# A change to a kernel

A Trainium2 kernel in Tile. Each change is traced through the code before it is run; then its result is given, and at the end why.

## The inputs

From the reference program:

~~~python
D_MODEL = 1024
BATCH = 1
SEQ = 2048
DEPTH = 1
EPS = 1e-6
NEG_INF = -1e30
A_HEADS = 8
A_HEAD_DIM = 64
A_WIDTH = A_HEADS * A_HEAD_DIM
DILATED_PATTERNS = ((128, 1), (512, 4), (2048, 16))
A_BLOCK = 64
REL_BUCKETS = 32
REL_MAX_DISTANCE = 1024
B_HEADS = 8
B_Q_LORA = 256
B_KV_LORA = 128
B_QK_NOPE = 64
B_QK_ROPE = 32
B_V_DIM = 64
B_WIDTH = B_HEADS * B_V_DIM
ROPE_THETA = 10000.0
B_Q_BLOCK = 128
MIX_WIDTH = A_WIDTH + B_WIDTH
IN_PROJ_WIDTH = 3 * A_WIDTH + B_Q_LORA + B_KV_LORA + B_QK_ROPE
N_GROUPS = 4
EXPERTS_PER_GROUP = 8
N_EXPERTS = N_GROUPS * EXPERTS_PER_GROUP
TOP_K_IN_GROUP = 2
EXPERT_FF = 256
MOE_BLOCK = 128
kernel_name = "hymba_dilated_mla_hmoe_encoder"
_drawn_inputs = setup_inputs
def setup_inputs(seed: int = 0) -> dict:
    key = jax.random.key(seed)
    ks = jax.random.split(key, 24)
    f32 = jnp.float32
    nrm = lambda k, shape, fan_in: jax.random.normal(k, shape, f32) * (fan_in ** -0.5)
    gain = lambda k, shape: 1.0 + 0.02 * jax.random.normal(k, shape, f32)
    return {
        "x": jax.random.normal(ks[0], (BATCH, SEQ, D_MODEL), f32),
        "g_attn_norm": gain(ks[1], (DEPTH, D_MODEL)),
        "w_in": nrm(ks[2], (DEPTH, D_MODEL, IN_PROJ_WIDTH), D_MODEL),
        "rel_bias": 0.5 * jax.random.normal(ks[3], (REL_BUCKETS, A_HEADS), f32),
        "g_q_latent": gain(ks[4], (DEPTH, B_Q_LORA)),
        "w_q_up": nrm(ks[5], (DEPTH, B_Q_LORA, B_HEADS * (B_QK_NOPE + B_QK_ROPE)), B_Q_LORA),
        "g_kv_latent": gain(ks[6], (DEPTH, B_KV_LORA)),
        "w_kv_up": nrm(ks[7], (DEPTH, B_KV_LORA, B_HEADS * (B_QK_NOPE + B_V_DIM)), B_KV_LORA),
        "g_out_a": gain(ks[8], (DEPTH, A_WIDTH)),
        "g_out_b": gain(ks[9], (DEPTH, B_WIDTH)),
        "w_out": nrm(ks[10], (DEPTH, MIX_WIDTH, D_MODEL), MIX_WIDTH),
        "g_ffn_norm": gain(ks[11], (DEPTH, D_MODEL)),
        "w_router_group": nrm(ks[12], (DEPTH, D_MODEL, N_GROUPS), D_MODEL),
        "b_router_group": 0.01 * jax.random.normal(ks[13], (DEPTH, N_GROUPS), f32),
        "w_router_expert": nrm(ks[14], (DEPTH, D_MODEL, N_EXPERTS), D_MODEL),
        "b_router_expert": 0.01 * jax.random.normal(ks[15], (DEPTH, N_EXPERTS), f32),
        "w_gate": nrm(ks[16], (DEPTH, N_EXPERTS, D_MODEL, EXPERT_FF), D_MODEL),
        "w_up": nrm(ks[17], (DEPTH, N_EXPERTS, D_MODEL, EXPERT_FF), D_MODEL),
        "w_down": nrm(ks[18], (DEPTH, N_EXPERTS, EXPERT_FF, D_MODEL), EXPERT_FF),
        "g_final": gain(ks[19], (D_MODEL,)),
    }
def setup_inputs(seed=0):
    import zlib
    import numpy as np
    out = dict(_drawn_inputs(seed))
    spreads = {}
    factors = {'g_q_latent': 3.161,
     'g_out_a': 3.303,
     'g_out_b': 3.027,
     'g_ffn_norm': 2.773,
     'b_router_group': 5.816,
     'b_router_expert': 6.113,
     'g_final': 2.838}
    for name, (base, spread) in spreads.items():
        noise = np.random.default_rng([zlib.crc32(name.encode()), seed]).standard_normal(out[name].shape)
        drawn = base * np.exp(spread * noise) if base else spread * noise
        out[name] = __import__('jax').numpy.asarray(drawn.astype(out[name].dtype))
    for name, factor in factors.items():
        out[name] = (out[name] * factor).astype(out[name].dtype)
    return out
~~~

## The kernel

This version passes the check below. Parts that the changes do not touch are left out, as marked.

~~~python
import math
from contextlib import ExitStack
from itertools import chain
import numpy as np
import concourse.bass as bass
import concourse.tile as tile
from concourse import mybir
from concourse.ap import dram_disjoint_views
from concourse.masks import make_identity
F32 = mybir.dt.float32
F32R = mybir.dt.float32r
F16 = mybir.dt.float16
# ... lines 13 to 17 left out
PSUM = bass.MemoryType.PSUM
S, D = 2048, 1024
# ... lines 20 to 28 left out
class K:
# ... lines 30 to 49 left out
    def consts(self, ctx):
# ... lines 51 to 55 left out
        self.vbs = self.cp.tile([128, 2], F32, name="vb_scale")
# ... lines 57 to 63 left out
    def phase1(self):
# ... lines 65 to 67 left out
        with ExitStack() as ctx:
            hp = ctx.enter_context(tc.tile_pool(name="hT", bufs=1))
            c3 = ExitStack()
            rawp = c3.enter_context(tc.tile_pool(name="p1raw", bufs=2, side="right"))
            sm = ctx.enter_context(tc.tile_pool(name="p1sm", bufs=2))
            ev = ctx.enter_context(tc.tile_pool(name="p1ev", bufs=2))
            hT = [hp.tile([128, 8, S], F32R, name="hT_hi"), hp.tile([128, 8, S], F32R, name="hT_lo")]
# ... lines 75 to 81 left out
            def load_raw(cols):
                t = rawp.tile([128, 2048], F32, name="raw")
# ... lines 84 to 90 left out
            pt = ctx.enter_context(tc.tile_pool(name="p1pt", bufs=2, space=PSUM))
            pm = ctx.enter_context(tc.tile_pool(name="p1pm", bufs=4, space=PSUM))
            c1, c4 = ExitStack(), ExitStack()
            cev = c4.enter_context(tc.tile_pool(name="p1cev", bufs=2, side="right"))
            xp = c1.enter_context(tc.tile_pool(name="p1x", bufs=2))
# ... lines 96 to 106 left out
            for h in range(2):
                r = rawp.tile([128, 2048], F32, name="raw")
# ... lines 109 to 117 left out
                self.rsqrt(sm, ss[:, 1:2], ss[:, 0:1], 1, 1.0 / D, "rs")
                return ss[:, 1:2]
            def scale_x(c, rs):
                nc.vector.scalar_tensor_tensor(xns[c], xts[c], rs, gb, op0=ALU.mult, op1=ALU.mult)
                if c + 2 < NT:
                    load_x(c + 2)
            def stage_a(c):
                scale_x(c, norm_x(c))
            def stage_b(c):
                xn = xns.pop(c)
                for q in range(2):
                    ps = pt.tile([128, 4, 128], F32, name="pT")
                    for j in range(4):
                        nc.tensor.transpose(ps[:, j], xn[:, (4 * q + j) * 128:(4 * q + j + 1) * 128], self.ident)
                    sl = (slice(None), slice(4 * q, 4 * q + 4), slice(c * 128, c * 128 + 128))
                    nc.scalar.activation(hT[0][sl], ps, AF.Copy)
                    nc.vector.tensor_sub(hT[1][sl], ps, hT[0][sl])
            def stage_c(c):
                ps = pm.tile([128, 512], F32, name="pm")
                n = 0
                for a, b in ((0, 0), (1, 0), (0, 1)):
                    for j in range(8):
                        nc.tensor.matmul(ps[:, :416], hT[a][:, j, c * 128:c * 128 + 128], wcv[b][:, j],
                                         start=(n == 0), stop=(n == 23))
                        n += 1
                cj = cev.tile([128, 256], BF16, name="c_junk")
                nc.scalar.activation(cj, ps[:, 0:256], AF.Square, accum_out=self.css[:, 0, c:c + 1])
                nc.scalar.activation(cj[:, 0:128], ps[:, 256:384], AF.Square, accum_out=self.css[:, 1, c:c + 1])
                cs = cev.tile([128, 416], F32, name="c_sb")
                nc.scalar.activation(cs, ps[:, :416], AF.Copy)
                t = cev.tile([128, 4, 16], F32, name="c_rope")
                x1, x2, co, si = cs[:, 384:400], cs[:, 400:416], rope[:, 0, c], rope[:, 1, c]
                for i, (u, v) in enumerate(((x1, co), (x2, si), (x1, si), (x2, co))):
                    nc.gpsimd.tensor_mul(t[:, i], u, v)
                nc.gpsimd.tensor_sub(x1, t[:, 0], t[:, 1])
                nc.gpsimd.tensor_add(x2, t[:, 2], t[:, 3])
                nc.sync.dma_start(dr["c"][c], cs)
            def split_c(h):
                split(wcv[0][:, 4 * h:4 * h + 4], wcv[1][:, 4 * h:4 * h + 4], wraw[h])
            stage_a(0)
            split_c(0)
            stage_b(0)
            split_c(1)
            stage_a(1)
            rs = norm_x(2)
            stage_c(0)
            stage_b(1)
            scale_x(2, rs)
            jobs = [("v", g) for g in range(2)] + [("qk", g) for g in range(4)]
            raws = {}
            ws = {}
            sps = {}
            def fetch(i):
                kind, g = jobs[i]
                raws[i] = load_raw([(1024 + 256 * g, 256)] if kind == "v" else
                                   [(128 * g, 128), (512 + 128 * g, 128)])
            def split_job(i):
                if i % 2 == 0:
                    if 0 not in sps:
                        sps[0] = [sps["pool"].tile([128, 2048], F32R, name="w_hi"),
                                  sps["pool"].tile([128, 2048], F32R, name="w_lo")]
                    w = sps[0]
                else:
                    w = [t[:, :2048] for t in wc]
                kind, g = jobs[i]
                r = raws.pop(i)
                if kind == "v":
                    split(w[0], w[1], r)
                else:
                    for q in range(2):
                        src = r.rearrange("p (j q h n) -> p j q h n", j=8, q=2, h=2)[:, :, q]
                        dst = [t.rearrange("p (j h q n) -> p j h q n", j=8, h=2, q=2)[:, :, :, q] for t in w]
                        split(dst[0], dst[1], src)
                ws[i] = [t.rearrange("p (j n) -> p j n", j=8) for t in w]
            def vscale():
                am = sm.tile([128, 4], F32, name="vmax")
                for i in range(2):
                    nc.scalar.activation(hT[0][:, :, 1792:], raws[i].rearrange("p (j n) -> p j n", j=8), AF.Square, accum_out=am[:, i:i + 1])
                    yield
                nc.vector.tensor_reduce(am[:, 2:3], gb, axis=AX.X, op=ALU.max, apply_absolute_value=True)
# ... lines 198 to 216 stand in the diff
                    sps["pool"] = c3.enter_context(tc.tile_pool(name="p1split", bufs=1))
                    split_job(0)
                if c:
                    stage_c(c)
            c4.close()
            css2 = self.css.rearrange("p a c -> p (a c)")
            nc.vector.tensor_scalar(self.css[:, 0], self.css[:, 0], 0.5, None, op0=ALU.mult)
            self.rsqrt(sm, css2, css2, 2 * NT, 1.0 / 128, "rq")
            vts = [ev.tile([128, 4, VW], F16, name=f"v_sb{i}", bufs=1) for i in range(2)]
            for t in vts:
                nc.vector.memset(t, 1.0)
            for i, (kind, g) in enumerate(jobs):
                w = ws.pop(i)
                if i == 2:
                    vc = self.v_copies()
                if i == len(jobs) - 1:
                    c3.close()
                    self.pre3()
                if i + 1 < len(jobs):
                    split_job(i + 1)
                if i + 2 < len(jobs):
                    fetch(i + 2)
                if kind == "v":
                    for c in range(NT):
                        ps = pm.tile([128, 512], F32, name="pm")
                        n = 0
                        for a, b in PASS:
                            for j in range(8):
                                nc.tensor.matmul(ps[:, :256], hT[a][:, j, c * 128:c * 128 + 128], w[b][:, j],
                                                 start=(n == 0), stop=(n == 23))
                                n += 1
                        vt = vts[c % 2]
                        pv = ps[:, :256].rearrange("p (h n) -> p h n", h=4)
                        nc.scalar.activation(vt[:, :, 0:64], pv, AF.Copy, scale=vsc)
                        nc.vector.scalar_tensor_tensor(vt[:, :, 65:129], pv, vsc, vt[:, :, 0:64],
                                                       op0=ALU.mult, op1=ALU.subtract)
                        nc.sync.dma_start(
                            AP(dr["va"], (c * 128 * 8 + 4 * g) * VW, [[8 * VW, 128], [1, 4 * VW]]),
                            vt.rearrange("p h n -> p (h n)"))
                else:
                    for hh in range(2):
                        for n4 in range(4):
                            ps = pm.tile([128, 512], F32, name="pm")
                            n = 0
                            for a, b in PASS:
                                for j in range(8):
                                    nc.tensor.matmul(ps, w[b][:, j, hh * 128:hh * 128 + 128],
                                                     hT[a][:, j, n4 * 512:n4 * 512 + 512],
                                                     start=(n == 0), stop=(n == 23))
                                    n += 1
                            if i >= 3 or n4 % 2:
                                next(vc, None)
                            qs = [qkp.tile([128, 512], F32R, name=f"qk_sb{t}") for t in range(2)]
                            nc.scalar.activation(qs[0], ps, AF.Copy, scale=sq)
                            nc.vector.scalar_tensor_tensor(qs[1], ps, sq, qs[0], op0=ALU.mult, op1=ALU.subtract)
                            for t in range(2):
                                nc.sync.dma_start(dr["qk"][2 * g + hh, t, :, n4 * 512:n4 * 512 + 512], qs[t].bitcast(F32))
    def pow2_scale(self, sm, psp, am, k, scale, inv_dram=None, inv=None):
        nc = self.nc
        m = sm.tile([128, 8], F32, name="p2")
        ps = psp.tile([128, 4, 128], F32, name="pT")
        nc.tensor.matmul(ps[:, 0, 0:2], self.ones, am[:, 0:2], start=True, stop=True)
        yield
        nc.vector.tensor_copy(m[:, 4:6], ps[:, 0, 0:2])
        nc.vector.tensor_add(m[:, 0:1], m[:, 4:5], m[:, 5:6])
        nc.vector.tensor_mul(m[:, 6:7], am[:, 2:3], am[:, 2:3])
        nc.vector.scalar_tensor_tensor(m[:, 0:1], m[:, 0:1], k, m[:, 6:7], op0=ALU.mult, op1=ALU.mult)
        nc.vector.tensor_scalar(m[:, 1:2], m[:, 0:1], 1e-30, 1e30, op0=ALU.max, op1=ALU.min)
        mi = m.bitcast(I32)
        nc.vector.tensor_scalar(mi[:, 1:2], mi[:, 1:2], 1, None, op0=ALU.logical_shift_right)
        nc.vector.tensor_scalar(mi[:, 1:2], mi[:, 1:2], float(127 << 22), None, op0=ALU.add)
        nc.vector.tensor_single_scalar(mi[:, 2:3], mi[:, 1:2], 0x7F800000, op=ALU.bitwise_and)
        nc.vector.tensor_scalar(scale.bitcast(I32), mi[:, 2:3], -1.0, float((127 + 14 + 127) << 23),
                                op0=ALU.mult, op1=ALU.add)
        dst = mi[:, 3:4] if inv is None else inv.bitcast(I32)
        nc.vector.tensor_scalar(dst, mi[:, 2:3], -float(14 << 23), None, op0=ALU.add)
        if inv_dram is not None:
            nc.sync.dma_start(inv_dram, m[:, 3:4])
        yield
    def v_copies(self):
        nc, dr = self.nc, self.dram
        R = 8 * VW
        va, v1, v1e, v4, v4e = (dr[n] for n in ("va", "v1", "v1e", "v4", "v4e"))
        for c in range(0, 16, 4):
            nc.sync.dma_start(AP(v1, 8 * c * R, [[8 * R, 4], [128 * R, 15], [1, 8 * R]]),
                              AP(va, (128 * c + 4) * R, [[128 * R, 4], [8 * R, 15], [1, 8 * R]]))
            yield
        for e, i0 in enumerate((0, 6, 116, 122)):
            nc.sync.dma_start(AP(v1e, e * 96 * R, [[6 * R, 16], [1, 6 * R]]),
                              AP(va, i0 * R, [[128 * R, 16], [1, 6 * R]]))
            if e % 2:
                yield
        for a in range(4):
            for x in (0, 16):
                nc.sync.dma_start(AP(v4, (a * 32 + x) * R, [[3 * 128 * R, 4], [128 * R, 3], [1, 16 * R]]),
                                  AP(va, (4 * a * 128 + 16 + x) * R, [[128 * R, 4], [32 * R, 3], [1, 16 * R]]))
            yield
        for e, i0 in enumerate((0, 24, 80, 104)):
            nc.sync.dma_start(AP(v4e, e * 96 * R, [[24 * R, 4], [4 * 96 * R, 4], [1, 24 * R]]),
                              AP(va, i0 * R, [[512 * R, 4], [128 * R, 4], [1, 24 * R]]))
            yield
    def vb_scale(self, pool, psp, sm):
        nc, io = self.nc, self.io
        t = pool.tile([128, 2048], F32, name="raw")
        w, g, j = t[:, 0:1024], t[:, 1024:1152], t[:, 1152:1664]
        nc.sync.dma_start(w, io["w_kv_up"][0])
        nc.sync.dma_start(g, AP(io["g_kv_latent"], 0, [[0, 128], [1, 128]]))
        am = self.cp.tile([128, 4], F32, name="vbmax")
        nc.vector.memset(am[:, 1:2], 0.0)
        yield
        nc.scalar.activation(j.rearrange("p (h n) -> p h n", h=8), w.rearrange("p (h n) -> p h n", h=8)[:, :, 64:128],
                             AF.Square, accum_out=am[:, 0:1])
        nc.vector.tensor_reduce(am[:, 2:3], g, axis=AX.X, op=ALU.max, apply_absolute_value=True)
        yield
        yield from self.pow2_scale(sm, psp, am, 128.0, self.vbs[:, 0:1], None, self.vbs[:, 1:2])
    def bias_tables(self, pool, hi, psp):
        nc, io, dr = self.nc, self.io, self.dram
        a = pool.tile([128, 2048], F32, name="raw")
        b = pool.tile([128, 2048], F32, name="raw")
        cols = {"oh1": (0, 713), "oh4": (720, 672), "oh16": (1400, 256)}
        for n, (c, w) in cols.items():
            nc.sync.dma_start(a[:33, c:c + w], io[n])
        rb = a[:33, 1700:1708]
        nc.vector.memset(rb, -1e30)
        nc.sync.dma_start(a[:32, 1700:1708], io["rel_bias"])
        yield
        oh = [hi[:33, i] for i in range(3)]
        for o, (c, w) in zip(oh, cols.values()):
            nc.vector.tensor_copy(o[:, 0:w], a[:33, c:c + w])
        rbh, rbl = hi[:33, 3, 0:8], hi[:33, 3, 16:24]
        nc.vector.tensor_copy(rbh, rb)
        nc.vector.tensor_sub(rbl, rb, rbh)
        yield
        def table(src, n, dst):
            ps = psp.tile([128, 512], F32, name="pT")
            nc.tensor.matmul(ps[:8, :n], rbh, src, start=True, stop=False)
            nc.tensor.matmul(ps[:8, :n], rbl, src, start=False, stop=True)
# ... lines 354 to 372 stand in the diff
        nc, tc, dr = self.nc, self.tc, self.dram
        self.c_pre = ExitStack()
        self.pre = self.c_pre.enter_context(tc.tile_pool(name="p3pre", bufs=1, side="right"))
        self.Qs, self.Ks = {}, {}
        self.t16 = self.pre.tile([128, 8, 128], F32, name="t16")
        self.t1 = self.pre.tile([128, 8, 256], F32, name="t1")
        self.load_qk(0, self.pre)
        nc.sync.dma_start(self.t16, AP(dr["r16"], 0, [[1, 128], [256, 8], [1, 128]]))
        for c in range(16):
            nc.sync.dma_start(self.t1[8 * c:8 * c + 8], AP(dr["t1"], (15 - c) * 16, [[496, 8], [8 * 496, 8], [1, 256]]))
    def pre4(self, step):
        nc, io = self.nc, self.io
        f = lambda t: t[:, 0:1536].rearrange("p (k n) -> p k n", k=2)
        if step == 0:
            self.wq = [f(self.pre.tile([128, S], F32R, name=n)) for n in ("QA16", "KA")]
            self.wqraw = f(self.pre.tile([128, S], F32R, name="KB").bitcast(F32))
            nc.sync.dma_start(self.wqraw, io["w_q_up"][0].rearrange("(k p) n -> p k n", p=128))
            nc.sync.dma_start(self.glat[:, 0:2], io["g_q_latent"][0].rearrange("(k p) -> p k", p=128))
            nc.sync.dma_start(self.glat[:, 2:3], io["g_kv_latent"].rearrange("a p -> p a"))
        else:
            k = step - 1
            g = self.glat[:, k:k + 1]
            nc.scalar.activation(self.wq[0][:, k], self.wqraw[:, k], AF.Copy, scale=g)
            nc.vector.scalar_tensor_tensor(self.wq[1][:, k], self.wqraw[:, k], g, self.wq[0][:, k],
                                           op0=ALU.mult, op1=ALU.subtract)
    def pre_b(self, step):
        nc, io, dr = self.nc, self.io, self.dram
        if step == 0:
            self.raw2 = self.pre.tile([128, 8, 128], F32, name="t16")
            nc.sync.dma_start(self.raw2.rearrange("p h n -> p (h n)"), io["w_kv_up"][0])
        else:
            t = self.pre.tile([128, 8, 256], F32, name="t1").rearrange("p h n -> p (h n)")
            self.cs = t[:, 0:512].rearrange("p (a t n) -> p a t n", a=2, t=NT)
            nc.sync.dma_start(self.cs, io["rope"])
            t = self.pre.tile([128, S], F32R, name="KB").bitcast(F32)
            self.c4 = [t[:, 384 * c:384 * c + 384] for c in range(4)]
            for c in range(4):
                nc.sync.dma_start(self.c4[c], dr["c"][c, :, 0:384])
    def load_qk(self, h, pool):
        nc, dr = self.nc, self.dram
        QA = self.Qs[h, 16] = pool.tile([128, S], F32R, name="QA16")
        for t in range(2):
            nc.sync.dma_start(QA[64 * t:64 * t + 64].bitcast(F32), dr["qk"][h, t, 0:64])
        self.Ks[h] = [pool.tile([128, S], F32R, name=n) for n in ("KA", "KB")]
        for t in range(2):
            for half in range(2):
                nc.sync.dma_start(self.Ks[h][t][64 * half:64 * half + 64].bitcast(F32), dr["qk"][h, t, 64:128])
    def phase3(self):
        nc, tc, io, dr = self.nc, self.tc, self.io, self.dram
        with ExitStack() as ctx:
            q1 = ctx.enter_context(tc.tile_pool(name="p3q", bufs=1))
            wk = ctx.enter_context(tc.tile_pool(name="p3w", bufs=3))
            tp = ctx.enter_context(tc.tile_pool(name="p3tab", bufs=1))
            ot = ctx.enter_context(tc.tile_pool(name="p3o", bufs=1))
            vp = ctx.enter_context(tc.tile_pool(name="p3v", bufs=2))
            psS = ctx.enter_context(tc.tile_pool(name="p3S", bufs=3, space=PSUM))
            psT = ctx.enter_context(tc.tile_pool(name="p3T", bufs=3, space=PSUM))
            psO = ctx.enter_context(tc.tile_pool(name="p3O", bufs=2, space=PSUM))
            Qs, Ks, vs = self.Qs, self.Ks, {}
            def perm_q(h, pat, r):
                if r == 0:
                    Qs[h, pat] = q1.tile([128, S], F32R, name=f"QA{pat}", bufs=1)
                Q, src = Qs[h, pat], Qs[h, 16]
                if pat == 1:
                    nc.scalar.activation(Q.rearrange("p (t c y) -> p t c y", c=16, y=8)[:, 4 * r:4 * r + 4],
                                         src.rearrange("p (c t y) -> p t c y", c=16, y=8)[:, 4 * r:4 * r + 4], AF.Copy)
                else:
                    nc.scalar.activation(
                        Q.rearrange("p (r t a y) -> p r t a y", r=4, t=4, a=4)[:, r],
                        src.rearrange("p (a r t y) -> p r t a y", a=4, r=4, t=4)[:, r], AF.Copy)
            def load_v(p):
                R = 8 * VW
                t = vp.tile([128, 63, 2, VW], F16, name="v")
                f = t.rearrange("p b h n -> p b (h n)")
                def ld(np_, b0, nb, src):
                    nc.sync.dma_start(f[:np_, b0:b0 + nb], AP(src, p * 2 * VW, [[R, np_], [np_ * R, nb], [1, 2 * VW]]))
                vs[p] = t
                ld(128, 0, 16, dr["va"])
                yield
                ld(128, 16, 15, dr["v1"])
                ld(96, 31, 4, dr["v1e"])
                yield
                ld(128, 35, 12, dr["v4"])
# ... lines 456 to 470 left out
            next(vl)
            next(vl)
# ... lines 473 to 517 left out
            def qk(s):
# ... lines 519 to 523 left out
                for w in ws:
                    _, nx, na, _ = geom(pat, w)
# ... lines 526 to 531 left out
            def soft1(s):
# ... lines 533 to 538 left out
                for w in ws:
                    x0, nx, na, nh = geom(pat, w)
                    n = na * nx
                    tb = tab[:, h]
                    out, in0 = sb[:, o:o + n], d["S"][:, o:o + n]
                    if nh == 1:
                        tb = tb[:, ::-1]
                    elif pat == 4:
                        tb = tb.rearrange("p (a x) -> p a x", a=na)[:, :, ::-1][:, :, x0:x0 + nx]
                    else:
                        tb = tb.rearrange("p (a x) -> p a x", a=na)[:, :, x0:x0 + nx]
                    if nh == 2:
                        out, in0 = (t.rearrange("p (a x) -> p a x", a=na) for t in (out, in0))
                    nc.vector.tensor_tensor_reduce(
                        out, in0, tb, scale=-1.0, scalar=1e38, op0=ALU.add, op1=ALU.min,
# ... lines 554 to 556 left out
            def soft2(s):
# ... lines 558 to 563 left out
                _, nx, na, nh = geom(pat, ws[0])
# ... lines 565 to 577 left out
            def trans(s):
# ... lines 579 to 585 left out
                for w in ws:
                    for half in range(geom(pat, w)[3]):
                        vb, nk = vblk(pat, w, half)
                        nc.tensor.transpose(ps[:nk, b], d["P"][:, o:o + nk], self.ident)
                        blocks.append((w, b, vb, nk))
# ... lines 591 to 593 left out
                for _, i, _, nk in blocks:
# ... lines 595 to 601 left out
            def low(s):
                hi, lo, _, runs, ps = state[s]["T"]
                for b0, b1, nk in runs:
                    nc.vector.tensor_sub(lo[:nk, b0:b1], ps[:nk, b0:b1], hi[:nk, b0:b1])
            def pv(s):
# ... lines 607 to 609 left out
                vt = vs[h // 2]
                u = s % U
                g0, g1 = next(g for g in GROUPS if g[0] <= u < g[1])
# ... lines 613 to 617 left out
                for wi, w in enumerate(ws):
                    bl = [x for x in blocks if x[0] == w]
                    o = ps[:, w0 + wi]
                    for n, (_, b, vb, nk) in enumerate(bl):
                        last = n == len(bl) - 1
                        V = vt[:nk, vb, h % 2]
# ... lines 624 to 664 left out
    def mla(self):
# ... lines 666 to 670 left out
        with ExitStack() as ctx:
            self.open5()
            pq = ctx.enter_context(tc.tile_pool(name="p4q", bufs=1))
            pp = ctx.enter_context(tc.tile_pool(name="p4", bufs=1))
# ... lines 675 to 681 left out
            sm = ctx.enter_context(tc.tile_pool(name="p4sm", bufs=2))
# ... lines 683 to 685 left out
            wk = ctx.enter_context(tc.tile_pool(name="p4w", bufs=3))
            psS = ctx.enter_context(tc.tile_pool(name="p4S", bufs=2, space=PSUM))
            psM = ctx.enter_context(tc.tile_pool(name="p4M", bufs=2, space=PSUM))
            psO = ctx.enter_context(tc.tile_pool(name="p4O", bufs=1, space=PSUM))
            psX = ctx.enter_context(tc.tile_pool(name="p4X", bufs=1, space=PSUM))
# ... lines 691 to 758 left out
            def pv(s):
                m, kp = divmod(s, 8)
                h, n = divmod(m, 4)
                hi, lo, _ = state.pop(s)
# ... lines 763 to 824 left out
    def mla_prep(self, ctx, SC, PASS, VB, ckvT, wkv, QK, vsc):
        nc, tc, io, dr = self.nc, self.tc, self.io, self.dram
        wk = ctx.enter_context(tc.tile_pool(name="p2w", bufs=2))
        pt = ctx.enter_context(tc.tile_pool(name="p2t", bufs=2, space=PSUM))
        pq = ctx.enter_context(tc.tile_pool(name="p2q", bufs=2, space=PSUM))
        pv = ctx.enter_context(tc.tile_pool(name="p2v", bufs=1, space=PSUM))
        px = ctx.enter_context(tc.tile_pool(name="p2x", bufs=1, space=PSUM))
# ... lines 832 to 853 left out
        def stage_a2(c):
            cn = cns.pop(c)
            ps = pt.tile([128, 4, 128], F32, name="pT")
# ... lines 857 to 892 left out
        def krows(n4):
            ps = pt.tile([128, 4, 128], F32, name="pT")
# ... lines 895 to 903 left out
        def kprep(n4):
            sl = slice(512 * n4, 512 * n4 + 512)
            ps = pt.tile([128, 4, 128], F32, name="pT")
# ... lines 907 to 945 left out
        def slot(i, dt=F32R):
            t = p.tile([128, 2048], F32R, name=f"s{i}")
            return t if dt == F32R else t.bitcast(dt)
        self.slot = slot
# ... lines 950 to 956 left out
    def ahead5(self, t):
# ... lines 958 to 990 left out
        if t >= -30:
# ... lines 992 to 995 left out
            for f, c in steps.get(t, ()):
# ... lines 997 to 1014 left out
    def funcs5(self):
# ... lines 1016 to 1022 left out
        wk = self.c5n.enter_context(tc.tile_pool(name="p5n", bufs=1, side="right"))
        sm = self.c5n.enter_context(tc.tile_pool(name="p5ns", bufs=3, side="right"))
# ... lines 1025 to 1110 left out
    def phase5(self):
# ... lines 1112 to 1122 left out
        sm = self.sm5 = self.c6.enter_context(tc.tile_pool(name="p5s", bufs=2))
        pr = self.c6.enter_context(tc.tile_pool(name="p5r", bufs=1, space=PSUM, side="right"))
        pgA = self.pgA = self.c6.enter_context(tc.tile_pool(name="p6g", bufs=1, space=PSUM, side="right"))
        with ExitStack() as ctx:
            ctx.push(self.c5n)
            wk = ctx.enter_context(tc.tile_pool(name="p5w", bufs=2))
            w2 = ctx.enter_context(tc.tile_pool(name="p5x", bufs=2))
            p = ctx.enter_context(tc.tile_pool(name="p5", bufs=1))
            cps = ExitStack()
            pm = cps.enter_context(tc.tile_pool(name="p5m", bufs=2, space=PSUM))
            pt = cps.enter_context(tc.tile_pool(name="p5t", bufs=2, space=PSUM))
# ... lines 1134 to 1142 left out
            def trans(c):
# ... lines 1144 to 1146 left out
                for q in range(2):
                    ps = pt.tile([128, 4, 128], F32, name="pT")
# ... lines 1149 to 1153 left out
            def proj(c):
# ... lines 1155 to 1157 left out
                t = [pm.tile([128, 2, 512], F32, name="pm") for _ in range(2 if last else 1)]
                d["ps"] = ps = [t[0][:, 0], t[1][:, 0]] if last else [t[0][:, 0], t[0][:, 1]]
                d["pt"] = t[0]
# ... lines 1161 to 1169 left out
            def resid(c, half=None):
                d = st[c]
                x1 = d["x1"]
                if half is None:
                    nc.vector.tensor_add(x1, d["pt"].rearrange("p a b -> p (a b)"), x1)
# ... lines 1175 to 1203 left out
            def trans2(c, qs=(0, 1)):
                x1 = st[c]["x1"].rearrange("t (j q) -> t j q", j=8)
                single = c >= NT - 2
                if (c % 2 == 0 or single) and qs[0] == 0:
                    st["hT"] = [w2.tile([128, 8, 256], F32R, name=f"hT{i}", bufs=1) for i in range(1 if single else 2)]
                for q in qs:
                    ps = pt.tile([128, 4, 128], F32, name="pT")
                    for j in range(4):
                        nc.tensor.transpose(ps[:, j], x1[:, 4 * q + j], self.ident)
                    if single:
                        nc.scalar.activation(st["hT"][0].bitcast(F32)[:, 4 * q:4 * q + 4, 0:128], ps, AF.Copy)
                        continue
                    hi, lo = st["hT"]
# ... lines 1217 to 1219 left out
            def logits1(c, lg):
                hT = st.pop("hT")[0].bitcast(F32)
                for j in range(8):
                    nc.tensor.matmul(lg, hT[:, j, 0:128], self.wr[:, j], start=(j == 0), stop=(j == 7))
# ... lines 1224 to 1228 left out
            def group_of(c):
                g, t0 = next((g, t0) for g, (t0, T) in enumerate(GROUPS) if t0 <= c < t0 + T)
# ... lines 1231 to 1233 left out
            def logits(c):
                hi, lo = st.pop("hT")
# ... lines 1236 to 1252 left out
            def route(g):
                t0, N = GROUPS[g]
                L = LG.pop(g)[:, 0:N]
                V, T = nc.vector, sm.tile([128, 12, 4], F32, name="rt1", bufs=2)
# ... lines 1257 to 1341 left out
                for t in range(N):
                    for k in range(2):
# ... lines 1344 to 1347 left out
                        for _ in range(3):
# ... lines 1349 to 1504 left out
            def some(k):
# ... lines 1506 to 1512 left out
                for _ in range(2 * k if 13 <= n < 15 else k):
                    if next(routes, None) == "pe":
# ... lines 1515 to 1525 left out
            def ahead(it, k):
                for _ in range(k):
                    next(it, None)
            def finish_logits(n):
                nonlocal routes
                for _ in lgs:
                    pass
                g = {5: 0, 9: 1, 13: 2}.get(n)
                if g is not None:
                    until(None)
                    routes = chain(route(g), choose()) if g == 1 else route(g)
# ... lines 1537 to 1562 left out
            def first_trans(x, xT, qs):
                for q in qs:
                    ps = pt.tile([128, 4, 128], F32, name="pT")
# ... lines 1566 to 1571 left out
            for n in range(NT - 1):
                pj = proj(n)
                even = n % 2 == 0
                ahead(pj, 1)
# ... lines 1576 to 1580 left out
                ahead(pj, 1)
# ... lines 1582 to 1596 left out
                ahead(pj, 2)
# ... lines 1598 to 1622 left out
                if even:
                    for _ in pj:
                        pass
                    if n >= 2:
                        lgs = logits(n - 1)
                        next(lgs)
# ... lines 1629 to 1642 left out
                for _ in pj:
# ... lines 1644 to 1646 left out
            ahead(pj, 1)
# ... lines 1648 to 1653 left out
            for _ in lgs:
                pass
            trans2(n - 1)
            ahead(pj, 1)
            resid2(n - 1)
            for _ in logits1(n - 1, pgA.tile([128, 512], F32, name="bank")[:, 0:36]):
# ... lines 1660 to 1662 left out
            ahead(pj, 1)
# ... lines 1664 to 1670 left out
            ahead(pj, 1)
            trans2(n, (0,))
            some(4)
            ahead(pj, 1)
            first_trans(xa, xT0, (0,))
            some(4)
            ahead(pj, 1)
# ... lines 1678 to 1680 left out
            ahead(pj, 1)
            for _ in routes:
                pass
            ahead(pj, 1)
            first_trans(xb, xT1, (0,))
            for _ in pj:
# ... lines 1687 to 1700 left out
            for _ in logits1(n, st[n]["pt"][:, 1, 0:36]):
# ... lines 1702 to 1706 left out
            self.pp = [self.c0.enter_context(tc.tile_pool(name="p6" + name, bufs=bufs, space=PSUM))
# ... lines 1708 to 1710 left out
            for _ in self.gate_up(ps0, xT0, gu0):
# ... lines 1712 to 1718 left out
            next(gu)
            next(routes)
            next(gu)
            for _ in routes:
# ... lines 1723 to 1726 left out
            hT = self.trans_h(t2(1), [t2(2)])
            fin = finish()
            next(fin)
            psd = self.down(hT, w0[1])
            for a, b, c in late:
                nc.vector.tensor_sub(a, b, c)
            for _ in range(10):
                next(fin)
            for _ in gu:
# ... lines 1736 to 1749 left out
    def trans_h(self, h, hT):
# ... lines 1751 to 1754 left out
        nc.scalar.activation(hT[0], ps, AF.Copy)
        if len(hT) == 2:
            nc.vector.tensor_sub(hT[1], ps, hT[0])
        return hT
    def down(self, hT, w):
        parts = ((0, 0), (1, 0), (0, 1)) if len(hT) == 2 else ((0, 0),)
        w = w if len(hT) == 2 else [w.rearrange("p (a b) -> p a b", a=2)]
        ps = self.pp[1].tile([128, 2, 512], F32, name="pd")
        for half in range(2):
            k = [(a, b, j) for a, b in parts for j in range(2)]
            for n, (a, b, j) in enumerate(k):
                self.nc.tensor.matmul(ps[:, half], hT[a][:, j], w[b][:, j, 512 * half:512 * half + 512],
# ... lines 1767 to 1771 left out
    def moe(self):
        nc, tc, io, dr = self.nc, self.tc, self.io, self.dram
        PASS = ((0, 0), (0, 1), (1, 0))
        wsrc, tab, gather, slot = self.wsrc, self.tab, self.gather, self.slot
        c0, c1 = self.c0, ExitStack()
        with c0:
            rp = c1.enter_context(tc.tile_pool(name="p6r", bufs=2, side="right"))
            wk = c0.enter_context(tc.tile_pool(name="p6w", bufs=2))
            sm = c0.enter_context(tc.tile_pool(name="p6m", bufs=4))
            one = c0.enter_context(tc.tile_pool(name="p6o", bufs=1))
            pgB, _, pt, _ = self.pp
# ... lines 1783 to 1807 left out
            def trans(x, n):
# ... lines 1809 to 1813 left out
                for q in range(2):
                    ps = pt.tile([128, 4, 128], F32, name="pT")
# ... lines 1816 to 1825 left out
            def gate_up(xT, w, n):
                ps = pgB.tile([128, 2, 256], F32, name="pgB") if n % 2 else self.pgA.tile([128, 512], F32, name="bank").rearrange("p (a b) -> p a b", a=2)
                for _ in self.gate_up(ps, xT, w[0]):
                    pass
                return act_h(ps)
            def trans_h(h, parts=2):
                hT = [wk.tile([128, 2, 128], F32R, name=f"hT{i}") for i in range(parts)]
                return self.trans_h(h, hT if parts == 2 else [hT[0].bitcast(F32)])
# ... lines 1834 to 1865 left out
            def get_down(n, hT):
                k, b = blocks[n]
                outs[n] = scaled(self.down(hT, split[k][1]), recs[k][:, b])
# ... lines 1869 to 1877 left out
            hT = trans_h(h, 1)
            outs[1] = scaled(self.down(hT, split[1][1]), self.rec0[1][:, 0])
# ... lines 1880 to 1882 left out
            for _ in fin:
# ... lines 1884 to 1889 left out
            for n in range(2, NB + 1):
                if n >= 3:
                    hT = trans_h(hs.pop(n - 1), 1 if blocks[n - 1][0] < 2 else 2)
# ... lines 1893 to 1910 left out
                if n >= 3:
                    get_down(n - 1, hT)
# ... lines 1913 to 1944 left out
            c1.close()
        self.final()
    def final(self):
        nc, tc, io, dr = self.nc, self.tc, self.io, self.dram
        out = io["out"][0].rearrange("(i c) d -> c i d", c=NT)
        with ExitStack() as ctx:
            wk = ctx.enter_context(tc.tile_pool(name="p7w", bufs=NT))
# ... lines 1952 to 1954 left out
            sm = ctx.enter_context(tc.tile_pool(name="p7s", bufs=4))
# ... lines 1956 to 2020 left out
DRAM = {
    "c": ((NT, 128, 416), F32), "va": ((S, 8, VW), F16), "v1": ((1920, 8, VW), F16), "v1e": ((384, 8, VW), F16),
    "v4": ((1536, 8, VW), F16), "v4e": ((1536, 8, VW), F16), "va_inv": ((128, 1), F32), "qk": ((8, 2, 128, S), F32),
# ... lines 2024 to 2057 left out
~~~

## The check

Each version is built for the chip and then run in the instruction-level simulator with its race detector on. The run must end, and the outputs must be finite and agree with the reference within bounds. A version can fail by a data race, a semaphore race, a deadlock, NaN or inf, wrong values, a read of memory that it has not written, or a refusal by the build. The simulator fills memory that was never written with NaN and refuses most reads of bytes that still belong to an earlier tile. Tile gives a tile its slot at its first write; tiles of one tag take their slots in the order in which the code first writes them, while other ready work may be reordered; a deadlock over slots is found when the kernel is built.

## Change 1, to the kernel above

~~~diff
--- before.py
+++ after.py
@@ -198,19 +198,23 @@
                 yield
                 yield from self.pow2_scale(sm, pt, am, float(D), vsc, dr["va_inv"])
             vs = vscale()
-            ahead = chain(self.bias_tables(rawp, hT[0][:, :, 1024:2048], pt), self.vb_scale(rawp, pt, sm))
+            tb = c1.enter_context(tc.tile_pool(name="p1tb", bufs=2, space=PSUM))
+            tables = self.bias_tables(rawp, hT[0][:, :, 1280:2048], tb)
+            vb = self.vb_scale(rawp, pt, sm)
             for c in range(NT):
                 if 0 < c < NT - 1:
                     stage_b(c + 1)
                 if c + 3 < NT:
                     stage_a(c + 3)
+                if c in (10, 11, 12, 13, 14):
+                    next(vs, None)
+                if c in (0, 2, 3, 4, 5, 6, 7, 8):
+                    next(tables, None)
+                if c in (2, 4, 5, 6):
+                    next(vb, None)
                 if c == 8:
                     fetch(0)
                     fetch(1)
-                if c in (10, 11, 12, 13, 14):
-                    next(vs, None)
-                for _ in range({0: 1, 2: 1, 3: 2, 4: 2, 5: 2, 6: 1, 7: 1, 8: 2}.get(c, 0)):
-                    next(ahead, None)
                 if c == NT - 1:
                     c1.close()
                     qkp = ctx.enter_context(tc.tile_pool(name="p1qk", bufs=2))
@@ -354,19 +358,19 @@
             nc.vector.tensor_copy(dst, ps[:8, :n])
         o1 = oh[0][:, 0:736].rearrange("p (d j) -> p d j", j=23)
         for y in range(8):
-            sl = b[:8, (y % 2) * 496:(y % 2) * 496 + 496]
+            sl = b[:8, (y % 4) * 496:(y % 4) * 496 + 496]
             table(o1[:, 0:31, 7 - y:23 - y], 496, sl)
             nc.sync.dma_start(AP(dr["t1"], y * 496, [[8 * 496, 8], [1, 496]]), sl)
             if y % 2:
                 yield
-        v4 = b[:8, 1000:1672]
+        v4 = b[:8, 0:672]
         for d0, d1 in ((0, 4), (4, 7)):
             table(oh[1][:, d0 * 96:d1 * 96], (d1 - d0) * 96, v4[:, d0 * 96:d1 * 96])
         for aa in range(4):
             src = v4[:, (3 - aa) * 96:(7 - aa) * 96]
             nc.sync.dma_start(AP(dr["r4"], aa * 3072, [[384, 8], [1, 384]]), src)
         yield
-        v16 = b[:8, 1700:1956]
+        v16 = b[:8, 992:1248]
         table(oh[2][:, 0:256], 256, v16)
         nc.sync.dma_start(AP(dr["r16"], 0, [[256, 8], [1, 256]]), v16)
     def pre3(self):
~~~

### Trace

1. The diff, in order.
 - A new PSUM pool `p1tb` (tag `pT`, 2 bufs) is entered in `c1`. `tables` writes into it, and its scratch `hi` becomes `hT[0][:, :, 1280:2048]`.
 - `vb_scale` is no longer chained behind the tables. `tables` and `vb` advance separately, at c = 0,2,3,4,5,6,7,8 and c = 2,4,5,6.
 - `next(vs, None)`, the tables and vb all move ahead of `fetch(0)`/`fetch(1)`.
 - Inside `b` (tag `raw`), staging goes from 2 to 4 pieces of 496 columns, `v4` moves to 0:672 and `v16` to 992:1248.

2. PSUM space. `p1pt` has 2 bufs of `[128, 4, 128]` F32, which is 2048 bytes and one bank each: 2 banks. `p1pm` has 4 bufs of `[128, 512]` F32: 4 banks. `p1tb` has 2 bufs of `[128, 512]` F32: 2 banks. The sum is 8, and the Trainium skill's PSUM page gives 8 banks of 2 KiB per partition, so the printed pools fill it exactly. Lines 75-81 and 96-106 are left out; the printed phase 1 code names no PSUM pool besides `pt` and `pm`. A pool held from `consts` would also have to coexist with phase 3's `bufs=3`, `bufs=3`, `bufs=2`, which already claim at least 8 banks.

3. Pool nesting. `tb` is entered after `pt` and `pm`, so it is on top of the PSUM stack. `c1.close()` at c = 15 releases it before `xp`. No SBUF pool is added. Is anything of `tb` used after c = 15? The table generator's last step decides that, counted next.

4. Count of `tables`. Its yields come after the `rel_bias` load, after `rbl`, after y = 1, 3, 5, 7, and after the r4 stores: seven. The eighth `next` runs r16 and ends. With the new trips:
 - c=0: loads
 - c=2: casts into `hi`
 - c=3: y 0,1
 - c=4: y 2,3
 - c=5: y 4,5
 - c=6: y 6,7
 - c=7: r4
 - c=8: r16

 Eight trips, eight steps; all of r16 is issued at c = 8, and `next(tables, None)` absorbs the end. `tb` is idle by c = 15.

5. Does scratch in `hT[0]` collide with real data? `stage_b(c + 1)` runs at trip c and writes columns 128(c+1) onward, 128 wide. At c = 7 it writes 1024:1152, and at c = 8 it writes 1152:1280. Under the old slice starting at 1024 those would have destroyed one-hots still needed at c = 7 and 8. Under 1280:2048 they stop exactly at the lower edge. `stage_b(10)` at c = 9 writes 1280:1408, after r16's matmuls in code order. That write-after-read is between ScalarE and TensorE on one tracked tile, which Tile orders. `vscale` writes columns 1792 onward as junk at c = 10 and 11, also later.

6. Scratch widths. `hi[:33, i]` is now [33, 768]. The casts write 713, 672 and 256 columns. `oh[0][:, 0:736]` fits in 768. Does the `o1` view read the unwritten columns 713:736? The highest element is d = 30, j = 22 (y = 0): 30·23 + 22 = 712, the last one written. `oh[1]` is read to 672 and `oh[2]` to 256. `rbh` and `rbl` sit in row 3 at 0:8 and 16:24, both written at c = 2. Every read finds written data.

7. The `raw` tag, 2 slots. First writes in code order are: wraw 0, wraw 1, `a` (c=0), vb's `t` (c=2), `b` (c=3, the first `table` copy), raws[0], raws[1] (c=8). `a` and `t` take the slots that `split_c(0)` and `split_c(1)` free. `b` needs a third slot while `a` and `t` occupy two: does it hang? `a`'s last reads are the `o` casts and the `rbh`/`rbl` instructions in the second table step at c = 2, which need neither `t` nor `b`. So `a` frees on its own and `b` takes its slot.

 `t` is last touched by the Square and `tensor_reduce` in vb's second step, at c = 4, so raws[0] has a slot. `b` is last read by the r16 store at c = 8. The diff places `next(tables, None)` above `fetch(0)`/`fetch(1)`, so raws[1] waits only on earlier work. With the old ordering in that trip, raws[1] would have preceded b's last use. No cycle remains.

8. Count of `vb`. Yields: after the memset, after the reduce, and two in `pow2_scale`. The four trips c = 2, 4, 5, 6 run everything up to the final yield, including both `self.vbs` writes: `scale.bitcast(I32)` and `inv.bitcast(I32)`. Nothing follows that yield, so `vbs` is fully written.

9. `pow2_scale` still uses `pt`. Its `ps` is first written at c = 5 and read at c = 6 by `tensor_copy(m[:, 4:6], ps[:, 0, 0:2])`, after `stage_b(7)`'s two `pT` tiles. One slot is held, and the other serves q = 0 and then q = 1. No circular wait.

10. `vs` keeps trips 10 to 14, and raws[0] and raws[1] are fetched at c = 8. Its five steps are Square, Square, reduce, matmul, rest. The move above `fetch` never meets it in the same trip. `gb`, which it reads at c = 12, is used before `c1.close()` at 15.

11. Regions of `b`. `(y % 4) * 496 + 496` peaks at 1984, under 2048. y = 4..7 rewrite 0:1984 while the stores of y = 0..3 may still be reading. DMA completion is out of order, but Tile places a semaphore wait for each write-after-read on the tile. `v4` at 0:672 overlaps the pieces of y = 4 and 5 (0:496, 496:992) and comes after them. `v16` at 992:1248 overlaps y = 6 (992:1488) and is disjoint from `v4`. The r4 slices span (3−aa)·96 to (7−aa)·96, at most 672, all filled by the two tables of 384 and 288 columns. `VectorE` writes SBUF from a single PSUM input, which is legal, and 496 columns stay under one bank's 512.

12. DRAM targets `t1`, `r4`, `r16` are unchanged in address and still written well before `pre3`, which runs in the last job.

13. Weighing. The counts, slots, scratch columns and banks all close. The riskiest new access is the late table reads of `hi` at c = 7 and 8, beside `stage_b(8)` and `stage_b(9)`; `hT[0][:, :, 1280:2048]` closes it with no column to spare. The next is the three-way use of `raw`, closed by `a` dying at c = 2 and by `fetch` moving below the tables. The remaining doubt is an unseen PSUM tile in the lines left out. The forecast is a pass.

Verdict before the run: it passes the check (chance of passing: 90 in 100).

### Result

The version passed the check. It also gave the right result on a Trainium2 chip.

## Why change 1 passed

A near version deadlocked:

~~~text
DeadlockException: Deadlock detected!
Tile raw_882 (needed by I-883, InstDMACopy from kernel.py::86) is waiting for a slot of tag 'raw' (without tag= or offset=, a tile's tag is its name) of pool 'p1raw' (bufs=2); all of that tag's slots are held by raw_283, raw_880.
Tile c_sb_1057 (needed by I-1058, InstActivation from kernel.py::147) is waiting for a slot of tag 'c_sb' (without tag= or offset=, a tile's tag is its name) of pool 'p1cev' (bufs=2); all of that tag's slots are held by c_sb_917, c_sb_986.
[cut]
~~~

From that version to this one:

~~~diff
--- before.py
+++ after.py
@@ -207,7 +207,4 @@
                 if c + 3 < NT:
                     stage_a(c + 3)
-                if c == 8:
-                    fetch(0)
-                    fetch(1)
                 if c in (10, 11, 12, 13, 14):
                     next(vs, None)
@@ -216,4 +213,7 @@
                 if c in (2, 4, 5, 6):
                     next(vb, None)
+                if c == 8:
+                    fetch(0)
+                    fetch(1)
                 if c == NT - 1:
                     c1.close()
~~~

The version was most exposed at the `raw` tag of `p1raw`, which has two slots. Around c = 8 three tiles want them: `b` from `bias_tables`, `raws[0]` and `raws[1]`. The last work on `b` is the eighth table step, the r16 copy and its `nc.sync.dma_start`. In this version `next(tables, None)` stands before `fetch(0)` and `fetch(1)`, so `raws[1]` waits only for work already issued.

The near version differs only in having both fetches before the `vs`, table and vb steps of that trip. Its message says `raw_882`, needed by DMA copy I-883, waits while `raw_283` and `raw_880` hold the tag. From creation order these are likely `raws[1]`, `b` and `raws[0]`. `raws[0]` is read only by `vscale` at c = 10 and by `split_job(0)` at c = 15, and `b` could be freed only by the r16 store that follows I-883.

The second line fits a blocked sync queue: `c_sb_1057` waits on `c_sb_917` and `c_sb_986`, numbered after I-883 and freed by `nc.sync.dma_start(dr["c"][c], cs)`. That `load_raw` also issues on sync is likely; its DMA lines are left out.

The rule, from the code and the message: where an engine issues its instructions in the written order, a tile's slot must not need work issued on the same queue behind the transfer that waits for it.

The trace in hindsight. Step 7 decided it: with the old ordering, "raws[1] would have preceded b's last use", which is what the near version's run hit. It did not name the likely blocked sync queue, which the `c_sb` line suggests. Recounted: seven yields and eight table trips, highest `o1` element 712, staging peak 1984, PSUM 2 + 4 + 2 = 8 banks. Steps 2 and 13 rested partly on left-out lines for PSUM; the pass settles that the pools fit. Step 5's account of the old slice under the new trips was not run, but follows from `stage_b(8)` writing 1024:1152 before the r4 tables.

To carry over. When a generator's steps are spread over more loop trips, list the first writes of each tag it shares with prefetches in code order, and check that the slot each load needs can come free without work held behind that load.
